# A change to a kernel

A Trainium2 kernel in Tile. Each change is traced through the code before it is run; then its result is given, and at the end why.

## The inputs

From the reference program:

~~~python
D_MODEL = 1024
BATCH = 1
SEQ = 512
DEPTH = 1
LN_EPS = 1e-5
RMS_EPS = 1e-6
GLA_HEADS = 4
GLA_DK = D_MODEL // 2
GLA_DV = D_MODEL
GLA_HK = GLA_DK // GLA_HEADS
GLA_HV = GLA_DV // GLA_HEADS
GLA_GATE_RANK = 16
GLA_TAU = 16.0
GLA_CHUNK = 64
MLA_HEADS = 8
MLA_Q_RANK = 384
MLA_KV_RANK = 256
MLA_NOPE = 128
MLA_ROPE = 64
MLA_V = 128
MLA_QK = MLA_NOPE + MLA_ROPE
ROPE_THETA = 10000.0
Q_BLOCK = 128
D_FF = 4 * D_MODEL
N_BRANCH = 2
DEEPNORM_ALPHA = (2.0 * DEPTH) ** 0.25
DEEPNORM_BETA = (8.0 * DEPTH) ** -0.25
IN_SPLITS = (GLA_DK, GLA_DK, GLA_DV, GLA_DV, GLA_GATE_RANK, MLA_Q_RANK, MLA_KV_RANK + MLA_ROPE, N_BRANCH * D_MODEL)
D_IN = sum(IN_SPLITS)
kernel_name = 'hybrid_gla_mla_deepnorm_block'
~~~

The reference program's inputs, by name, type and shape:

~~~text
x: float32 [1, 512, 1024]
positions: int32 [1, 512]
ln_in_g: float32 [1024]
ln_in_b: float32 [1024]
w_in: float32 [1, 1024, 5840]
w_gla_a2: float32 [1, 16, 512]
b_gla_a2: float32 [1, 512]
gla_norm_g: float32 [1, 1024]
w_o_gla: float32 [1, 1024, 1024]
q_a_norm_g: float32 [1, 384]
w_q_b: float32 [1, 384, 1536]
kv_a_norm_g: float32 [1, 256]
w_kv_b: float32 [1, 256, 2048]
w_o_mla: float32 [1, 1024, 1024]
b_gate: float32 [1, 2048]
w_out: float32 [1, 1024, 1024]
ln1_g: float32 [1, 1024]
ln1_b: float32 [1, 1024]
w_ff1: float32 [1, 1024, 4096]
w_ff2: float32 [1, 4096, 1024]
ln2_g: float32 [1, 1024]
ln2_b: float32 [1, 1024]
~~~

## The kernel

This version passes the check below. Parts that the changes do not touch are left out, as marked.

~~~python
import math
from contextlib import ExitStack
import numpy as np
import concourse.bass as bass
import concourse.tile as tile
from concourse import mybir
from concourse._compat import with_exitstack
F32 = mybir.dt.float32
F32R = mybir.dt.float32r
BF = mybir.dt.bfloat16
I32 = mybir.dt.int32
U8 = mybir.dt.uint8
# ... lines 13 to 15 left out
P = 128
T = 512
D = 1024
NT = T // P
# ... lines 20 to 22 left out
GH = 4
HV = 256
# ... lines 25 to 28 left out
ROPE = 64
HQ = NOPE + ROPE
DFF = 4 * D
ALPHA = 2.0 ** 0.25
C_Q, C_K, C_V, C_R, C_A, C_G = 0, 512, 1024, 2048, 3072, 3792
# ... lines 34 to 36 left out
LKR = 656
# ... lines 38 to 46 left out
def tile_hybrid_block(ctx: ExitStack, tc: tile.TileContext, I, out, dbg=None):
# ... lines 48 to 50 left out
    pa = ctx.enter_context(tc.tile_pool(name="pa", bufs=32))
    pb = ctx.enter_context(tc.tile_pool(name="pb", bufs=22))
# ... lines 53 to 62 left out
    def A(shape, dt=F32, n="a"):
        tag, bufs = ("C", 8) if n in TAG_C else (n, TAG_W[n]) if n in TAG_W else ("A", 24)
        return pa.tile(shape, dt, tag=tag, bufs=bufs, name=nm(n))
    def B(shape, dt=F32, n="b"):
        return pb.tile(shape, dt, tag="B", name=nm(n))
# ... lines 68 to 72 left out
    def MM(n="mm"):
        return pm.tile([P, T], F32, tag="mm", name=nm(n))
# ... lines 75 to 79 left out
    vtt = nc.vector.tensor_tensor
    vts = nc.vector.tensor_scalar
    stt = nc.vector.scalar_tensor_tensor
    gtt = nc.gpsimd.tensor_tensor
    mm = nc.tensor.matmul
    def bcast_row(name):
        t = A([P, D], F32, "bc")
        src = I[name]
        nc.scalar.dma_start(t, bass.AP(tensor=src.tensor, offset=src.offset, ap=[[0, P], [1, D]]))
        return t
    def split(src, hi, lo, scale=None):
        if scale is None:
            act(hi, src, AF.Copy)
            return vtt(lo, src, f(hi), op=ALU.subtract)
        else:
            act(hi, src, AF.Copy, scale=scale)
            return stt(lo, src, scale, f(hi), op0=ALU.mult, op1=ALU.subtract)
# ... lines 97 to 100 left out
        for tt in tts:
# ... lines 102 to 113 left out
    stream = []
# ... lines 115 to 117 left out
    def plan(name, c0, n, k_lo=0, k_hi=None, heads=None, res=False, per=2, parts=1):
        w = I[name]
        K = w.shape[0] // P
        k_hi = K if k_hi is None else k_hi
        idx = []
        for k0 in range(k_lo, k_hi, per):
            nk = min(per, k_hi - k0)
            if heads is None:
                src = w.rearrange("(k p) n -> p k n", p=P)
                dmas = [(slice(0, nk), src[:, k0:k0 + nk, c0:c0 + n], None)]
            else:
                hw, h0, nh = heads
                src = w.rearrange("(k p) (h c) -> p k h c", p=P, c=hw)
                cw, np_ = n // nh // parts, n // parts
                dmas = [((kk, slice(i * np_, (i + 1) * np_)), src[:, k0 + kk, h0:h0 + nh, c0 + i * cw:c0 + (i + 1) * cw], cw)
                        for kk in range(nk) for i in range(parts)]
            idx.append(len(stream))
            stream.append({"dmas": dmas, "nk": nk, "n": n, "res": res})
        return {"idx": idx, "nk": k_hi - k_lo, "per": per}
# ... lines 137 to 150 left out
    def pump(i):
        fetch(i + 1 + DMA_AHEAD)
        while st["spl"] < min(len(stream), i + 2 + SPLIT_AHEAD):
# ... lines 154 to 156 left out
            nk, n = e["nk"], e["n"]
# ... lines 158 to 180 left out
    def spawn(g):
        active.append(g)
        return g
# ... lines 184 to 192 left out
    def finish(*gs):
        while any(g in active for g in gs):
            for g in list(active):
                if g in gs:
                    step(g)
    def part(x, i, c):
        return x[i][:, c] if isinstance(x, tuple) else x[:, i, c]
    def gemm_fm(pl, xs, n, evac, width=None, toks=slice(0, T), accs=None, guard=None):
        na = n // P
        accs = accs or [MM() for _ in range(na)]
        for k in range(pl["nk"]):
            hi, lo = weights(pl, k)
            xh, xl = part(xs[k], 0, toks), part(xs[k], 1, toks)
            first, last = k == 0, k == pl["nk"] - 1
            for a in range(na):
                c = slice(a * P, (a + 1) * P)
                o = accs[a][:, toks]
                mm(o, hi[:, c], xh, start=first, stop=False)
                mm(o, hi[:, c], xl, start=False, stop=False)
                mm(o, lo[:, c], xh, start=False, stop=last)
            if not last:
                tick(width)
        if guard:
            guard()
        if evac is not None:
# ... lines 218 to 223 left out
    def gemm_tm(pls, xs, n, evac, width=None, tts=range(NT), guard=None, ks=None, accs=None, new=None, fine=False):
        accs = {} if accs is None else accs
        ticks = [0]
        share = n <= 256 and len(pls) == 1 and len(tts) == NT
        nk = pls[0]["nk"]
        for k in ks or range(nk):
            ws = [weights(pl, k) for pl in pls]
            first, last = k == 0, k == nk - 1
            for tt in tts:
                c = slice(tt * P, (tt + 1) * P)
                xh, xl = xs[k][:, 0, c], xs[k][:, 1, c]
                for j, (hi, lo) in enumerate(ws):
                    if first:
                        if share and tt % 2:
                            accs[tt, j] = accs[tt - 1, j][:, 256:]
                        else:
                            accs[tt, j] = (new or MM)()
                    o = accs[tt, j][:, :n]
                    opens = first and not (share and tt % 2)
                    mm(o, xh, hi[:, :n], start=opens, stop=False, skip_group_check=share)
                    mm(o, xh, lo[:, :n], start=False, stop=False, skip_group_check=share)
                    mm(o, xl, hi[:, :n], start=False, stop=last, skip_group_check=share)
                ticks[0] += 1
                if fine is True or fine and ticks[0] % fine == 0:
                    tick(width)
            if not last and not fine:
                tick(width)
        if evac is None:
            return accs
        if guard:
            guard()
        todo = [(tt, j) for tt in tts for j in range(len(pls))]
        for i, (tt, j) in enumerate(todo):
            evac(tt, j, accs[tt, j])
            if i == len(todo) // 2 - 1:
                pump(pls[-1]["idx"][-1] + 1)
        tick(width)
    HOMES = "wwrawarawawawa"
    half = LAT // 2
    PL = {}
    for i in range(2):
        PL["lat", i] = plan("w_in", C_A + i * half, half, res=True)
# ... lines 266 to 289 stand in the diff
    FMO = (("11", 0), ("21", 1), ("t1", 2), ("22", 5), ("t2", 3), ("t3", 6), ("t4", 4))
    HELD = (("21", "f1"), ("21", "g0"), ("22", "g0"))
    ORDER = {"g0": ("11", "t1", "t2", "22", "t3", "21", "t4")}
    UNITS = {"g0": ("w_in", C_G, 2), "g1": ("w_in", C_G + D, 2), "f1": ("w_ff1", 3 * D, 2)}
    def plan_src(key, seq, homes):
        PL[key] = []
        for n, op in enumerate(seq):
            PL[key].append(len(stream))
            stream.append({"src": lambda q=(key, op): WQ[q], "nk": 2, "n": T, "res": False, "ahead": 2,
                           "home": homes[n % len(homes)]})
    def u_src(key, i, j, g):
        name, c0, gs = UNITS[key]
        src = I[name].rearrange("(k p) n -> p k n", p=P)
        c0 += (j * gs + g) * 256
        return src[:, i:8:2, c0:c0 + 256]
    def u_sum(key, a, to, g, x, new=None):
        src = WQ[key, (a, g)]
        t = WQ[key, (to, g)] = src if new is None else new
        with tc.issue_after(st["lo"].ins):
            vtt(t, src, x, op=ALU.add)
    def plan_unit(*seq):
        for key, op in seq:
            for g in range(UNITS[key][2]):
                PL[key, op, g] = len(stream)
                e = {"nk": 4, "n": 256, "res": False}
                if op[0] != "t" and (op, key) not in HELD:
                    e["dmas"] = [(slice(0, 4), u_src(key, int(op[0]) - 1, int(op[1]) - 1, g), None)]
                else:
                    e["src"] = lambda q=(key, (op, g)): WQ[q]
                    if key == "g0" and op in ("t1", "t2"):
                        e["ahead"], e["home"] = 2, "wr"[g]
                if op == ("t1" if key == "g0" else "22"):
                    e["post"] = lambda raw, q=(key, "t1", "t2", g): u_sum(*q, WQ[q[0], ("22", q[3])] if q[0] == "g0" else raw)
                    if key == "f1":
                        e["post2"] = lambda raw, q=(key, "12", "t3", g): u_sum(*q, raw)
                elif op == "t2":
                    e["post2" if key == "f1" else "post"] = lambda raw, q=(key, "t2", "t4", g): u_sum(*q, WQ[q[0], ("21", q[3])])
                stream.append(e)
    GATES = [("g0", op) for op in ORDER["g0"][:-1]] + [("g1", "11"), ("g0", "t4")] + [("g1", op) for op, _ in FMO[1:]]
    plan_unit(*GATES)
    plan_qr(0)
    PL["yg", 0] = plan("w_o_gla", 0, T)
    def plan_pair(pr):
        PL["qn", pr] = plan("w_q_b", 0, 2 * P, heads=(HQ, 2 * pr, 2))
        PL["kn", pr] = plan("w_kv_b", 0, 2 * P, heads=(2 * P, 2 * pr, 2))
        PL["mv", pr] = plan("w_kv_b", P, 2 * P, heads=(2 * P, 2 * pr, 2))
    plan_pair(0)
    plan_qr(1)
    PL["yg", 1] = plan("w_o_gla", T, T)
# ... lines 339 to 341 left out
    for mb in range(2):
        PL["ym", mb] = plan("w_o_mla", mb * T, T)
    for key in (("yg", 1), ("ym", 0), ("ym", 1)):
        for i in PL[key]["idx"]:
            stream[i]["fine"] = True
    def plan_zip(key, specs):
        pls = [{"idx": [], "nk": 8, "per": 2} for _ in specs]
        for k0 in range(0, 8, 2):
            for j, (name, c0, kb, res) in enumerate(specs):
                pls[j]["idx"] += plan(name, c0, T, kb + k0, kb + k0 + 2, res=res)["idx"]
        PL[key] = pls
    plan_zip("out", [("w_out", 0, 0, True), ("w_out", T, 0, True)])
    FC = 4
    F1 = [((0, 4), (4, 2), (6, 2))] + [tuple((b, 2) for b in range(0, 8, 2))] * 2 + [()]
# ... lines 356 to 358 left out
    for ci in range(FC):
        nb = 8
        for b, w in F1[ci]:
            PL["f1", ci, b] = plan("w_ff1", (fb + b) * P, w * P, res=(ci == 0 and b == 0), per=8 // w)
# ... lines 363 to 368 left out
    def ln_rows(src, dst, mv, on_act=False, behind=None):
# ... lines 370 to 385 left out
    def ln_transpose(rows, g, b, outs, hf, alt=False, n="h0"):
# ... lines 387 to 407 left out
    hT = []
    def ln_in0():
        behind = None
        for tt in range(2):
            behind = ln_rows(xt[tt], xt[tt], mvin[:, tt, :], on_act=tt == 0, behind=behind)
        yield from ln_transpose(xt, g_in, b_in, hT, 0, alt=True)
# ... lines 414 to 418 left out
    for dst, c0, n in ((cb[:, :n0], 0, n0), (masks[:, T - P:], n0, P), (cb[:, n0:], n0 + P, 32)):
# ... lines 420 to 443 left out
        for tt in range(NT):
# ... lines 445 to 466 left out
        vtt(tmp, src, cs, op=ALU.mult)
# ... lines 468 to 472 left out
        def e(a, j, ps):
            if lat[a] is None:
                lat[a] = A([P, LAT], F32, "lat")
            if (a + i) % 2 == 0:
                nc.vector.tensor_copy(lat[a][:, i * half:(i + 1) * half], ps[:, :half])
            else:
                act(lat[a][:, i * half:(i + 1) * half], ps[:, :half], AF.Copy)
# ... lines 480 to 489 left out
    def rms_T(c0, n, g, outs, rest):
        ss = S([P, NT], F32, "ss")
        for tt in range(NT):
# ... lines 493 to 496 left out
        rs = S([P, NT], F32, "rs")
        gtt(rs, ss, mhalf[:, :NT], op=ALU.pow)
        yield
        for tt in range(NT):
            vts(lat[tt][:, c0:c0 + n], lat[tt][:, c0:c0 + n], rs[:, tt:tt + 1], None, op0=ALU.mult)
        yield
        for k in range(n // P):
            p = PX()
            for tt in range(NT):
                nc.tensor.transpose(p[:, tt * P:(tt + 1) * P], lat[tt][:, c0 + k * P:c0 + (k + 1) * P], ident)
            yield
            o = A([P, 2, T], F32R, "latT")
            split(p, o[:, 0, :], o[:, 1, :], scale=g[:, k:k + 1])
            outs.append(o)
            rest.append(DR([P, 2, T], "latd"))
            nc.sync.dma_start(rest[-1], f(o))
    t_ln = [None]
    def latents():
        p = PX()
        for tt in range(NT):
            nc.tensor.transpose(p[:16, tt * P:(tt + 1) * P], lat[tt][:, 0:16], ident)
        act(wa, wa2, AF.Copy)
        vtt(wa[64:80], wa2[64:80], f(wa[64:80]), op=ALU.subtract)
        act(aT, wa2, AF.Copy, scale=0.0)
        yield
        for i in (0, 2):
            act(aT[32 * i:32 * i + 16], p[:16, :], AF.Copy)
        at = B([16, T], F32, "at")
# ... lines 525 to 528 left out
        for h in range(GH):
            z = PX()
            mm(z, wa[:, h * P:(h + 1) * P], aT, start=True, stop=True)
# ... lines 532 to 534 left out
            vts(g, z, bga[:, h:h + 1], 0.0, op0=ALU.add, op1=ALU.min)
            azs.append(az)
            GL.append(g)
            if h % 2 == 1:
                yield
        with tc.issue_after(last.ins):
            for h in range(GH):
                last = act(azs[h], azs[h], AF.Exp, scale=-1.0)
        yield
        with tc.issue_after(last.ins):
            for h in range(GH):
                last = act(azs[h], azs[h], AF.Ln, bias=1.0)
        t_ln[0] = last
        for h in range(GH):
            gtt(GL[h], GL[h], azs[h], op=ALU.subtract)
        yield
    def latents2():
# ... lines 552 to 556 left out
        for tt in range(NT):
            src = lat[tt][:, LKR:LKR + ROPE]
            vtt(kt1[:, tt], src, cs2[:, tt], op=ALU.mult)
            vtt(kt2[:, tt, 0:32], src[:, 32:64], sn2[:, tt, 0:32], op=ALU.mult)
            vtt(kt2[:, tt, 32:64], src[:, 0:32], sn2[:, tt, 32:64], op=ALU.mult)
        vtt(kr, kt1, kt2, op=ALU.add)
        yield
        yield from rms_T(LKV, KVR, kvg, ckT, ckd)
        ckT.clear()
        KK = A([P, 2, T], F32R, "KK")
        nc.gpsimd.memset(f(KK[ROPE:, 1, :]), 0.0)
        p = PX()
        for tt in range(NT):
            nc.tensor.transpose(p[:ROPE, tt * P:(tt + 1) * P], kr[:, tt], ident)
        yield
        for i in range(2):
            act(KK[i * ROPE:(i + 1) * ROPE, 0, :], p[:ROPE], AF.Copy)
        vtt(KK[:ROPE, 1, :], p[:ROPE], f(KK[:ROPE, 0, :]), op=ALU.subtract)
        KKs.append(KK)
    def lr(t2, s):
        v = t2[:, 0, :]
# ... lines 578 to 619 stand in the diff
            for p in range(4):
                t = B([P, 2, 256], F32R, "xr")
# ... lines 622 to 638 stand in the diff
            if n + 1 < len(RW) and RW[n + 1][1] not in nat:
                x_load(RW[n + 1][1])
            if ph in nat:
                i, h = nat[ph]
                x = [tuple(hT[2 * p + i][:, w, 256 * h:256 * h + 256] for w in range(2)) for p in range(4)]
            else:
# ... lines 645 to 660 stand in the diff
                    if (hf, pp) in RT:
                        tick(None)
            if ph in (0, 3, 2):
                for t in range(2):
# ... lines 665 to 679 stand in the diff
    def gla_levels(h):
        qk = QK[h]
        QK[h] = None
        rp = A([P, 2, T], F32, "rp")
        act(rp[:, 1, :], GL[h], AF.Copy)
        nc.gpsimd.memset(rp[:, 0, :], 0.0)
        SD = B([P, NT, P], F32, "SD")
        SDf = SD.rearrange("p t i -> p (t i)")
        s128 = s256 = None
        def advance(s):
            Rv, Pv = pairs(rp[:, 0, :], s), pairs(rp[:, 1, :], s)
            n = T // (2 * s)
            gtt(Rv[:, :, 0, :], Rv[:, :, 0, :], Pv[:, :, 1, s - 1:s].to_broadcast([P, n, s]), op=ALU.add)
            gtt(Pv[:, :, 1, :], Pv[:, :, 1, :], Pv[:, :, 0, s - 1:s].to_broadcast([P, n, s]), op=ALU.add)
        def vec(s):
            E = B([P, T], F32, "E")
            for w in range(2):
                act(pairs(E, s)[:, :, w, :], pairs(rp[:, w, :], s)[:, :, w, :], AF.Exp, scale=1.0 / 16.0)
            M = B([P, T], F32, "M")
            vtt(pairs(M, s), pairs(E, s), lr(qk, s), op=ALU.mult)
# ... lines 700 to 702 left out
        def take(s, p):
            nonlocal s128, s256
            if s <= 64:
                n, m = 64 // s, rows(s)
                mk = lmask[:m, LEVELS.index(s), :].rearrange("p (n s) -> p n s", s=s)
# ... lines 708 to 711 left out
            elif s == 128:
                s128 = B([P, 2, 2, P], F32R, "s128")
                split(p[:, :256].rearrange("p (a b) -> p a b", b=P), s128[:, 0], s128[:, 1])
            else:
                s256 = A([P, 2, 2, 2 * P], F32R, "s256")
                split(p.rearrange("p (a b) -> p a b", b=256), s256[:, 0], s256[:, 1])
        q1 = B([P, NT, 64], F32, "q1")
        act(q1, pairs(rp[:, 1, :], 1)[:, :, 1, :], AF.Exp, scale=1.0 / 16.0)
        xs = [B([P, 2, 192], F32, "x1") for _ in range(2)]
        for i in range(2):
            t2 = slice(2 * i * P, 2 * (i + 1) * P)
            act(xs[i][:, :, :P], qk[:, 1, t2].rearrange("p (t i) -> p t i", i=P), AF.Copy)
            vtt(xs[i][:, :, P:], q1[:, 2 * i:2 * i + 2, :],
                qk[:, 1, t2].rearrange("p (t n two) -> p t n two", t=2, two=2)[:, :, :, 1], op=ALU.mult)
# ... lines 726 to 728 left out
        for i in range(2):
            p = PX()
            for t in range(2):
                c = slice((2 * i + t) * P, (2 * i + t + 1) * P)
                mm(p[:, t * 192:(t + 1) * 192], qk[:, 0, c], xs[i][:, t, :], start=True, stop=True)
            px1.append(p)
# ... lines 735 to 737 left out
        for i, p in enumerate(px1):
            pt = p[:, :384].rearrange("p (t c) -> p t c", c=192)
            d = SD[:, 2 * i:2 * i + 2, :]
            vtt(d, pt[:, :, :P], ident[:, None, :].to_broadcast([P, 2, P]), op=ALU.mult)
# ... lines 742 to 744 left out
        while s < T:
            p = PX()
            if s <= 64:
                for tt in range(NT):
                    c = slice(tt * P, (tt + 1) * P)
                    mm(p[:rows(s), tt * 64:(tt + 1) * 64].rearrange("p (n s) -> p n s", s=s),
                       M[:, tt * P:tt * P + rows(s)], pairs(M[:, c], s)[:, :, 1, :], start=True, stop=True)
            elif s == 128:
                for i in range(2):
                    mm(p[:, i * P:(i + 1) * P], M[:, 2 * i * P:(2 * i + 1) * P],
                       M[:, (2 * i + 1) * P:(2 * i + 2) * P], start=True, stop=True)
            else:
                for j in range(2):
                    mm(p[:, j * 256:(j + 1) * 256], M[:, j * P:(j + 1) * P], M[:, 256:], start=True, stop=True)
            if prev is not None:
                take(*prev)
            prev = (s, p)
            s *= 2
            if s < T:
                M = vec(s)
            yield
        sd = A([P, 2, NT, P], F32R, "sd")
        act(sd[:, 0], SD, AF.Copy)
        gtt(sd[:, 1], SD, f(sd[:, 0]), op=ALU.subtract)
        take(*prev)
# ... lines 770 to 776 stand in the diff
            if i == j:
                return sd[:, w, i, :]
# ... lines 779 to 785 stand in the diff
            if i % 2 == 0:
# ... lines 787 to 795 stand in the diff
                yield
        vts(ss, ss, 4.0 / HV, 4.0 * RMS_EPS, op0=ALU.mult, op1=ALU.add)
        rs = S([P, NT], F32, "grs")
        gtt(rs, ss, mhalf[:, :NT], op=ALU.pow)
        yield
# ... lines 801 to 807 stand in the diff
            p = PX()
            for tt in range(NT):
                nc.tensor.transpose(p[:, tt * P:(tt + 1) * P], og[tt // 2][:, tt % 2, kk * P:(kk + 1) * P], ident)
            yield
            o = A([P, 2, T], F32R, "ogT")
            split(p, o[:, 0, :], o[:, 1, :], scale=glg[:, k:k + 1])
            ogT[k] = o
    omT = [None] * MH
    STAG = 3
    QS = [None] * MH
    scale = HQ ** -0.5
    tabs = []
    def tables():
        tab = A([P, 2, T], F32, "tab")
        for i, (src, c0) in enumerate(((cs2, 0), (sn2, 32))):
            p, w = PX(), B([P, NT, 4, 32], F32, "tabw")
            act(w, src[:, :, None, c0:c0 + 32].to_broadcast([P, NT, 4, 32]), AF.Copy)
            for tt in range(NT):
                nc.tensor.transpose(p[:, tt * P:(tt + 1) * P], w[:, tt].rearrange("p a b -> p (a b)"), ident)
            act(tab[:, i], p, AF.Copy)
        tabs.append(tab)
    def mla_qr(g):
# ... lines 830 to 832 left out
        ps = []
        def ev_qr(a, p):
            ps.append(p)
# ... lines 836 to 839 left out
            for i, (x, y, op) in enumerate(((ps[0], ps[1], ALU.subtract), (ps[1], ps[0], ALU.add))):
                t1 = B([P, T], F32, "rt1")
                t2 = B([P, T], F32, "rt2")
                with tc.issue_after(st["lo"].ins):
                    vtt(t1, x, cos, op=ALU.mult)
                    vtt(t2, y, sin, op=ALU.mult)
                    vtt(t1, t1, t2, op=op)
                q2 = [B([P, T], F32R, "q2") for _ in range(2)]
                split(t1, *q2, scale=scale)
                parts.append(q2)
# ... lines 850 to 857 left out
    def mla_pair(pr):
# ... lines 859 to 861 left out
        def ev_v(a, j, ps):
            t = B([P, 2, 256], F32R, "mv")
            split(ps[:, :256], t[:, 0, :], t[:, 1, :])
            vt[a] = t
        def ev_n(dst, sc):
            def e(a, ps):
                dst[a] = A([P, 2, T], F32R, "qn")
                split(ps, dst[a][:, 0, :], dst[a][:, 1, :], scale=sc)
            return e
        gemm_fm(PL["qn", pr], qlT, 256, ev_n(qn, scale))
        gemm_fm(PL["kn", pr], ckT, 256, ev_n(kn, None))
        return ([spawn(mla_head(2 * pr + a, a, qn[a], kn[a], vt)) for a in range(2)],
                lambda guard=None: gemm_tm([PL["mv", pr]], ckT, 256, ev_v, guard=guard))
    def mla_head(h, hl, qn, kn, vt):
        for _ in range((0 if h == MH - 1 else STAG) * hl):
# ... lines 877 to 880 left out
        for i in range(NT):
# ... lines 882 to 893 left out
            else:
                mm(o, qn[:, 0, c], kn[:, 0, :n], start=True, stop=False)
                mm(o, qn[:, 0, c], kn[:, 1, :n], start=False, stop=False)
                mm(o, qn[:, 1, c], kn[:, 0, :n], start=False, stop=False)
                mm(o, qs[:, c], KK[:, 0, :n], start=False, stop=False)
                mm(o, qs[:, c], KK[:, 1, :n], start=False, stop=True)
            Pm = P02[:, :P] if i == 0 else P02[:, P:] if i == 2 else B([P, T], F32, "Pm")
            mx = S([P, 1], F32, "mx")
            nc.vector.tensor_tensor_reduce(Pm[:, :n], o, masks[:, T - n:], scale=-1.0, scalar=3e38,
                                           op0=ALU.add, op1=ALU.min, accum_out=mx)
            sme = S([P, 1], F32, "sme")
            act(Pm[:, :n], Pm[:, :n], AF.Exp, scale=-1.0, bias=mx, accum_out=sme)
            nc.vector.reciprocal(sme, sme)
            vts(Pm[:, :n], Pm[:, :n], sme, None, op0=ALU.mult)
            Ps.append(Pm)
            if i != 0:
                yield
        PT = [A([P, 2, T], F32R, "PT0"), A([P, 2, T], F32R, "PT1"), B([P, 2, 256], F32R, "PT2")]
        plan_t = ([(i, 0, i) for i in range(4)], [(i - 1, 1, i) for i in range(1, 4)] + [(3, 3, 3)],
                  [(i - 2, 2, i) for i in range(2, 4)])
        for b, (pl, pt) in enumerate(zip(plan_t, PT)):
# ... lines 915 to 918 left out
            split(p[:, :n], pt[:, 0, :], pt[:, 1, :])
# ... lines 920 to 922 left out
        while vt[NT - 1] is None:
            yield
        o = PX()
        for j in range(NT):
            c = slice(hl * P, (hl + 1) * P)
            vh, vl = vt[j][:, 0, c], vt[j][:, 1, c]
            if j == 0:
                ph, pl, od = PT0[:, 0, :], PT0[:, 1, :], o
            elif j == 1:
                ph, pl, od = PT1[:, 0, :384], PT1[:, 1, :384], o[:, 128:]
            elif j == 2:
# ... lines 934 to 936 left out
            mm(od, vh, ph, start=j == 0, stop=False)
            mm(od, vh, pl, start=False, stop=False)
            mm(od, vl, ph, start=False, stop=j == NT - 1)
        yield
        om = A([P, 2, T], F32R, "omT")
        st["om"] = split(o, om[:, 0, :], om[:, 1, :])
        omT[h] = om
    def ln_in1():
# ... lines 945 to 954 left out
        yield from ln_transpose(xt, g_in, b_in, hT, 1, alt=False)
    hsd = []
    def h_early():
        for _ in range(0):
            yield
        Xs = []
        for p in range(4):
            raw = [B([P, T], F32, "hraw") for _ in range(2)]
            for i in range(2):
                h = hT[2 * p + i]
                vtt(raw[i], f(h[:, 0]), f(h[:, 1]), op=ALU.add)
            a11, a12, a21, a22 = raw[0][:, :256], raw[1][:, :256], raw[0][:, 256:], raw[1][:, 256:]
            X = [B([P, 2, 256], F32, "hx") for _ in range(2)]
            vtt(X[0][:, 0], a21, a22, op=ALU.subtract)
            vtt(X[0][:, 1], X[0][:, 0], a11, op=ALU.subtract)
            vtt(X[1][:, 0], a12, X[0][:, 1], op=ALU.add)
# ... lines 971 to 978 stand in the diff
                xs = [B([P, 2, 256], F32R, "hs") for _ in range(2)]
                split(x, *xs)
                for w in range(2):
                    nc.sync.dma_start(d[:, :, w], f(xs[w]))
                yield
    t_ln1 = spawn(ln_in1())
    t_prep = None
    for hf in range(2):
# ... lines 987 to 1000 stand in the diff
    finish(t_prep, t_lat)
    lv = [False] * GH
    def lane_levels():
        for h in range(GH):
            yield from gla_levels(h)
            lv[h] = True
    def lane_out():
        for h in range(GH):
            yield from gla_out(h)
    t_lv, t_out = spawn(lane_levels()), spawn(lane_out())
    def levels_upto(h):
# ... lines 1012 to 1021 stand in the diff
            for i in range(2):
                h = srcs[2 * p + i]
                vtt(raw[:, i], f(part(h, 0, slice(0, T))), f(part(h, 1, slice(0, T))), op=ALU.add)
            yield
            a11, a12, a21, a22 = raw[:, 0, :256], raw[:, 1, :256], raw[:, 0, 256:], raw[:, 1, 256:]
            X = A([P, 4, 256], F32, "hx")
            vtt(X[:, 0], a21, a22, op=ALU.subtract)
            vtt(X[:, 1], X[:, 0], a11, op=ALU.subtract)
            vtt(X[:, 2], a12, X[:, 1], op=ALU.add)
            vtt(X[:, 3], a11, a21, op=ALU.subtract)
            yield
            o = {0: (0, 0), 1: (1, 0), 4: (1, 1)}
            o = {ph: tuple(part(srcs[2 * p + i], w, slice(256 * h, 256 * h + 256)) for w in range(2))
                 for ph, (i, h) in o.items()}
            xs = new()
            for i in range(2):
                xh, xl = xs[i]
                split(X[:, 2 * i:2 * i + 2], xh, xl)
                o[(2, 5)[i]], o[(3, 6)[i]] = (xh[:, 0], xl[:, 0]), (xh[:, 1], xl[:, 1])
            yield
            ops.append(o)
    def u_load(key, op, dma=nc.sync.dma_start):
        for g in range(UNITS[key][2]):
            t = WQ[key, (op, g)] = A([P, 4, 256], F32, "wq")
            dma(t, u_src(key, *{"21": (1, 0), "22": (1, 1)}.get(op, (0, 1)), g))
            if op[0] == "t":
                nc.gpsimd.dma_start(t, u_src(key, *{"t1": (0, 0), "t3": (1, 1)}[op], g), accum_op=ALU.add)
    def unit(key, ops, evac, after=None, pb=None):
        bank, e1, e5, u2 = {}, {}, {}, {}
        def prod(op):
            ph = dict(FMO)[op]
            opens = ph in (0, 2, 1)
            for g in range(UNITS[key][2]):
                bk = ("a" if ph in (0, 3, 6, 4) else "b" if ph in (2, 5) else "c", g)
                if ph == 1 and key == "g0":
                    bank[bk] = bank["b", g]
                elif opens:
                    bank[bk] = (PX if ph == 1 else (pb or MM) if ph == 2 else MM)()
                o, it = bank[bk], PL[key, op, g]
                pump(it)
                hi, lo = stream[it]["w"]
                for k in range(4):
                    while len(ops) <= k or ph not in ops[k]:
                        tick(3)
                    xh, xl = ops[k][ph]
                    for a in range(2):
                        c = slice(a * P, (a + 1) * P)
                        oa = o[:, a * 256:(a + 1) * 256]
                        mm(oa, hi[:, k, c], xh, start=opens and k == 0 and a == 0, stop=False, skip_group_check=True)
                        mm(oa, hi[:, k, c], xl, start=False, stop=False, skip_group_check=True)
                        mm(oa, lo[:, k, c], xh, start=False, stop=k == 3, skip_group_check=True)
                    if k%2:
                        tick(3)
                if ph == 0:
                    e1[g] = B([P, T], F32, "e1")
                    act(e1[g], o, AF.Copy)
                elif ph == 1:
                    vtt(e1[g], o, e1[g], op=ALU.add)
                    evac(0, 0, g, e1[g], True)
                elif ph == 2:
                    e5[g] = B([P, T], F32, "e5")
                    act(e5[g], o, AF.Copy)
                elif ph == 3:
                    u2[g] = B([P, T], F32, "u2")
                    act(u2[g], o, AF.Copy)
                if ph == (5 if key == "g0" else 3):
                    vtt(u2[g], bank["b", g], u2[g], op=ALU.subtract)
# ... lines 1089 to 1092 left out
                elif ph == 4:
                    evac(0, 1, g, o, False)
            if after:
                after(op)
        return prod
    def gemm_unit(key, ops, evac, after=None):
        prod = unit(key, ops, evac, after)
        for op, _ in FMO:
            prod(op)
    gt = [None] * NK
    def gate(br, m, ps, tk):
        if gt[m] is None:
            gt[m] = A([P, 2, T], F32, "gt")
        act(gt[m][:, br, tk], ps, AF.Tanh, scale=0.5, bias=hbg[:, br * NK + m:br * NK + m + 1])
    def ev_gate(j, i, g, ps, _):
        for a in range(2):
            gate(1, 4 * j + 2 * g + a, ps[:, a * 256:(a + 1) * 256], slice(256 * i, 256 * i + 256))
    def ev_gate0(j, i, g, ps, _):
        for a in range(2):
            gate(0, 4 * j + 2 * g + a, ps[:, a * 256:(a + 1) * 256], slice(256 * i, 256 * i + 256))
    hops = []
    def h_load():
        for p in range(4):
            o = {0: (0, 0), 1: (1, 0), 4: (1, 1)}
            hops.append({ph: tuple(part(hT[2 * p + i], w, slice(256 * h, 256 * h + 256)) for w in range(2))
                         for ph, (i, h) in o.items()})
        for x, ph in enumerate((2, 3, 5, 6)):
            for p in range(4):
                t = B([P, 2, 256], F32R, "sh")
                nc.sync.dma_start(f(t), hsd[p][x // 2][:, x % 2])
                hops[p][ph] = (t[:, 0], t[:, 1])
            yield
    u_load("g0", "t1")
    u_load("g0", "22")
    u_load("g0", "t3")
# ... lines 1128 to 1134 stand in the diff
            u_load("g0", "21")
        if op == "t1":
            u_load("g1", "t1")
    def after(op):
        if op == "11":
            u_load("g1", "t3")
            u_load("g1", "21")
        if op in ("t2", "t4"):
            for outs, rest in {"t2": ((qlT, qld),), "t4": ((ckT, ckd),)}[op]:
                for d in rest:
                    outs.append(A([P, 2, T], F32R, "latT"))
                    nc.sync.dma_start(f(outs[-1]), d)
    prods = {"g0": unit("g0", hops, ev_gate0, after0), "g1": unit("g1", hops, ev_gate, after)}
    for key, op in GATES:
        prods[key](op)
        if op == "t4" and key == "g0":
            finish(*t_gla)
    hT = hops = None
    def y_gla(mb):
        def ev_y(a, ps):
            g = gt[mb * 4 + a]
            stt(g[:, 0, :], g[:, 0, :], 1.0, ps, op0=ALU.add, op1=ALU.mult)
        gemm_fm(PL["yg", mb], ogT, T, ev_y)
    mT = []
    def y_mla(mb, guard=None):
        def ev_y2(a, ps):
            g = gt[mb * 4 + a]
            stt(g[:, 1, :], g[:, 1, :], 1.0, ps, op0=ALU.add, op1=ALU.mult)
            vtt(g[:, 0, :], g[:, 0, :], g[:, 1, :], op=ALU.add)
            m = A([P, 2, T], F32R, "mT")
            st["om"] = split(g[:, 0, :], m[:, 0, :], m[:, 1, :], scale=0.5)
            mT.append(m)
        gemm_fm(PL["ym", mb], omT_lazy, T, ev_y2, guard=guard)
    class Lazy:
        def __getitem__(self, h):
            while omT[h] is None:
# ... lines 1171 to 1181 left out
    t1, mv = mla_pair(1)
    mv(lambda: finish(*t0))
    t2, mv = mla_pair(2)
    mv(lambda: finish(*t1))
    t3, mv = mla_pair(3)
    mv(lambda: finish(*t2))
    y_mla(0)
    res = []
    def residual():
        for tt in range(NT):
            t = A([P, D], F32, "res")
            nc.sync.dma_start(t, I["x"][tt * P:(tt + 1) * P, :])
            res.append(t)
# ... lines 1195 to 1197 left out
        act(bg, bg, AF.Copy, scale=ALPHA)
        act(bb, bb, AF.Copy, scale=ALPHA)
        yield
        while len(mT) < NK:
            yield
        for tt in range(NT):
            t = res[tt]
            with tc.issue_after(st["om"].ins):
                stt(t, t, mvin[:, tt, 0:1], bg, op0=ALU.subtract, op1=ALU.mult)
                stt(t, t, mvin[:, tt, 1:2], bb, op0=ALU.mult, op1=ALU.add)
            yield
    def ev_res(a, j, ps):
        vtt(res[a][:, j * T:(j + 1) * T], ps, res[a][:, j * T:(j + 1) * T], op=ALU.add)
    acc01 = {}
    t_res = spawn(residual())
    def out_early():
        gemm_tm(PL["out"], mT, T, None, tts=(0, 1), ks=range(4), accs=acc01, new=PX)
    y_mla(1, out_early)
    h1T = []
    def ln1(hf):
        for tt in (2 * hf, 2 * hf + 1):
            mv = S([P, 2], F32, "mv")
            ln_rows(res[tt], res[tt], mv)
        yield
        for k, _ in enumerate(ln_transpose(res, ln1g, ln1b, h1T, hf, n="h1")):
# ... lines 1223 to 1241 left out
        for tt in range(NT):
# ... lines 1243 to 1246 left out
    def ln2(tt, bst=None, end=None):
# ... lines 1248 to 1257 left out
        for src, c in ((r[:, :w], slice(0, w)), (r[:, w:] if end is None else end, slice(w, D))):
# ... lines 1259 to 1272 left out
    def win_sums(ci):
# ... lines 1274 to 1278 left out
        for hf in range(2):
            q12 = WQ.pop((("f2", ci), ("12", hf)))
            t1 = WQ[("f2", ci), ("T1", hf)] = A([P, 2, T], F32, "T1")
# ... lines 1282 to 1286 left out
            t2 = WQ[("f2", ci), ("T2", hf)] = A([P, 2, T], F32, "T2")
# ... lines 1288 to 1306 left out
    def win_f2(ci, hid):
        bank = {}
        for n, (op, hf, ph) in enumerate(WIN):
# ... lines 1310 to 1326 left out
            if n in (5, 6):
                t2, q21 = WT.pop((ci, n - 5))
# ... lines 1329 to 1352 left out
    class Halves:
        def __init__(self, ts, j, g, a):
            self.ts, self.j, self.g, self.a = ts, j, g, a
        def __getitem__(self, ix):
            _, w, c = ix
# ... lines 1358 to 1361 left out
    hops, t_h1 = [], []
# ... lines 1363 to 1367 left out
    WT = {}
# ... lines 1369 to 1459 left out
def _host(inputs):
    arrays = {n: np.ascontiguousarray(np.asarray(inputs[n]).reshape(s)) for n, s in _FLAT.items()}
    def cols(name):
# ... lines 1463 to 1492 left out
~~~

## The check

Each version is built for the chip and then run in the instruction-level simulator with its race detector on. The run must end, and the outputs must be finite and agree with the reference within bounds. A version can fail by a data race, a semaphore race, a deadlock, NaN or inf, wrong values, a read of memory that it has not written, or a refusal by the build. The simulator fills memory that was never written with NaN and refuses most reads of bytes that still belong to an earlier tile. Tile gives a tile its slot at its first write; tiles of one tag take their slots in the order in which the code first writes them, while other ready work may be reordered; a deadlock over slots is found when the kernel is built. The race detector takes semaphore waits and drains, with what follows from them, as order. Queue order serves between TensorE's matmuls and transposes, except in the row-tile case below; on another engine it does not order a compute instruction's write after an earlier compute instruction's read, whatever the distance. It also counts as data races, when nothing orders them, two engines on one PSUM bank and 32-partition quadrant, reads included; two matmuls from different row tiles of one tiling mode into one bank and quadrant; and two Pool instructions in which different Q7 cores both read or both write the same 16 partitions, the cores being counted from each operand's start partition. A wait on an engine's compute instruction covers its earlier compute instructions. Most reads of SBUF or PSUM bytes last written under another tensor's name are refused, padding included.

## Change 1, to the kernel above

~~~diff
--- before.py
+++ after.py
@@ -266,24 +266,25 @@
     PL["q"] = plan("w_in", C_Q, T)
     PL["k"] = plan("w_in", C_K, T)
     WQ = {}
-    RY, RT, RA4 = (4, 4, 2, 2, 1, 2, 2), ((0, 0), (1, 0), (1, 1)), "t1"
+    RT, RA4 = ((0, 0), (1, 0), (1, 1)), "t1"
+    RY = {"r": (1, 1, 1, 1, 1, 1, 1), "v": (4, 4, 2, 2, 1, 2, 2)}
     RW = (("11", 0), ("21", 1), ("t2", 3), ("t1", 2), ("t3", 6), ("22", 5), ("t4", 4))
-    def r_src(op, hf):
+    COL = {"r": C_R, "v": C_V}
+    def tm_src(key, op, hf):
         i, j = int(op[0]) - 1, int(op[1]) - 1
-        c0 = C_R + j * T
+        c0 = COL[key] + j * T
         return I["w_in"].rearrange("(k p) n -> p k n", p=P)[:, 4 * hf + i:4 * hf + i + 3:2, c0:c0 + T]
-    PL["v", 0] = plan("w_in", C_V, T)
-    PL["r"] = []
-    for op, _ in RW:
-        for hf in range(2):
-            PL["r"].append(len(stream))
-            e = {"nk": 2, "n": T, "res": False, "ahead": 2, "home": "wwwwrwrwrwwwrw"[2 * RW.index((op, _)) + hf]}
-            if op[0] == "t":
-                e["src"] = lambda q=("r", op, hf): WQ[q]
-            else:
-                e["dmas"] = [(slice(0, 2), r_src(op, hf), None)]
-            stream.append(e)
-    PL["v", 1] = plan("w_in", C_V + T, T)
+    for key in ("r", "v"):
+        PL[key] = []
+        for n, (op, _) in enumerate(RW):
+            for hf in range(2):
+                PL[key].append(len(stream))
+                e = {"nk": 2, "n": T, "res": False, "ahead": 2, "home": "wwwwrwrwrwwwrw"[2 * n + hf]}
+                if op[0] == "t":
+                    e["src"] = lambda q=(key, op, hf): WQ[q]
+                else:
+                    e["dmas"] = [(slice(0, 2), tm_src(key, op, hf), None)]
+                stream.append(e)
     def plan_qr(g):
         PL["qr", g] = plan("w_q_b", NOPE, 4 * ROPE, heads=(HQ, 4 * g, 4), parts=2)
     HOME = {"w": ("whi", "wlo"), "r": ("wraw", "wraw"), "a": ("xh", "xl")}
@@ -578,42 +579,36 @@
         return bass.AP(tensor=v.tensor, offset=v.offset, ap=[v.ap[0], [2 * s, T // (2 * s)], [T + s, 2], [1, s]])
     def pairs(v, s):
         return v.rearrange("p (n two s) -> p n two s", two=2, s=s)
-    Vh = [None] * GH
-    Rg = [None] * GH
+    Vt = {(j, i): None for j in range(2) for i in range(2)}
+    Rg = {(j, i): None for j in range(2) for i in range(2)}
+    vn, rgn = [0, 0], [0, 0]
     ogT = [None] * NK
-    def proj_v(hp, guard=None):
-        hs = (2 * hp, 2 * hp + 1)
-        def e(a, j, ps):
-            for i, h in enumerate(hs):
-                if Vh[h] is None:
-                    Vh[h] = (A([P, NT, HV], F32R, "vh"), A([P, NT, HV], F32R, "vl"))
-                split(ps[:, i * HV:(i + 1) * HV], Vh[h][0][:, a, :], Vh[h][1][:, a, :])
-        gemm_tm([PL["v", hp]], hT, T, e, guard=guard, fine=3)
-    def silu(j, a, ps):
-        th = B([P, T], F32, "th")
-        act(th, ps, AF.Tanh, scale=0.5)
-        for i in range(2):
-            h = 2 * j + i
-            if Rg[h] is None:
-                Rg[h] = A([P, NT, HV], F32, "rg")
-            stt(Rg[h][:, a, :], th[:, i * HV:(i + 1) * HV], 1.0, ps[:, i * HV:(i + 1) * HV],
-                op0=ALU.add, op1=ALU.mult)
-            rgn[h] += 1
-    rgn = [0] * GH
-    def r_acc(to, op):
+    def tm_acc(key, to, op):
         for hf in range(2):
-            nc.gpsimd.dma_start(WQ["r", to, hf], r_src(op, hf), accum_op=ALU.add)
-    def r_load(to):
+            nc.gpsimd.dma_start(WQ[key, to, hf], tm_src(key, op, hf), accum_op=ALU.add)
+    def tm_load(key, to):
         for hf in range(2):
-            t = WQ["r", to, hf] = A([P, 2, T], F32, "wq")
-            nc.sync.dma_start(t, r_src("12", hf))
-    def r_prep():
-        for (fn, *args), wait in zip(((r_load, "t2"), (r_acc, "t2", "11"), (r_load, "t1"), (r_acc, "t2", "22"), (r_load, "t3"),
-                                      (r_acc, "t1", "11"), (r_acc, "t3", "22")), RY):
-            fn(*args)
+            t = WQ[key, to, hf] = A([P, 2, T], F32, "wq")
+            nc.sync.dma_start(t, tm_src(key, "12", hf))
+    def tm_prep(key):
+        for (fn, *args), wait in zip(((tm_load, "t2"), (tm_acc, "t2", "11"), (tm_load, "t1"), (tm_acc, "t2", "22"),
+                                      (tm_load, "t3"), (tm_acc, "t1", "11"), (tm_acc, "t3", "22")), RY[key]):
+            fn(key, *args)
             for _ in range(wait):
                 yield
-    def proj_r():
+    def silu(j, a, src):
+        th = B([P, T], F32, "th")
+        act(th, src, AF.Tanh, scale=0.5)
+        if Rg[j, a // 2] is None:
+            Rg[j, a // 2] = A([P, 2, T], F32, "rg")
+        stt(Rg[j, a // 2][:, a % 2, :], th, 1.0, src, op0=ALU.add, op1=ALU.mult)
+        rgn[j] += 1
+    def v_split(j, a, src):
+        if Vt[j, a // 2] is None:
+            Vt[j, a // 2] = (A([P, 2, T], F32R, "vh"), A([P, 2, T], F32R, "vl"))
+        split(src, *[t[:, a % 2, :] for t in Vt[j, a // 2]])
+        vn[j] += 1
+    def proj_tm(key, put):
         bank, e, xs = {}, {}, {}
         def x_load(ph):
             xs[ph] = []
@@ -622,17 +617,17 @@
                 x = (2, 3, 5, 6).index(ph)
                 nc.sync.dma_start(f(t), hsd[p][x // 2][:, x % 2])
                 xs[ph].append((t[:, 0], t[:, 1]))
-        def r_out(ph, bank, e):
+        def out(ph, bank, e):
             for t in range(2):
                 a, b = bank["a", t], bank["b", t]
                 if ph == 4:
-                    silu(0, 2 + t, a)
+                    put(0, 2 + t, a)
                 else:
                     o, x, y, op, j, tt = {1: (0, b, e.get((0, t)), ALU.add, 0, t), 6: (2, e.get((2, t)), a, ALU.subtract, 1, 2 + t),
                                           5: (3, b, e.get((3, t)), ALU.subtract, 1, t)}[ph]
                     vtt(e[o, t], x, y, op=op)
                     yield
-                    silu(j, tt, e[o, t])
+                    put(j, tt, e[o, t])
                 yield
         nat = {0: (0, 0), 1: (1, 0), 4: (1, 1)}
         for n, (op, ph) in enumerate(RW):
@@ -645,16 +640,16 @@
                 x = xs.pop(ph)
             opens = ph in (0, 1, 2)
             for hf in range(2):
-                it = PL["r"][2 * n + hf]
+                it = PL[key][2 * n + hf]
                 pump(it)
                 hi, lo = stream[it]["w"]
                 for pp in range(2):
                     xh, xl = x[2 * hf + pp]
                     for t in range(2):
-                        key = ("a" if ph in (0, 3, 6, 4) else "b", t)
+                        bk = ("a" if ph in (0, 3, 6, 4) else "b", t)
                         if ph in (0, 1) and not hf and not pp:
-                            bank[key] = MM()
-                        o, c = bank[key], slice(t * P, (t + 1) * P)
+                            bank[bk] = MM()
+                        o, c = bank[bk], slice(t * P, (t + 1) * P)
                         mm(o, xh[:, c], hi[:, pp], start=opens and not hf and not pp, stop=False, skip_group_check=True)
                         mm(o, xh[:, c], lo[:, pp], start=False, stop=False, skip_group_check=True)
                         mm(o, xl[:, c], hi[:, pp], start=False, stop=hf == 1 and pp == 1, skip_group_check=True)
@@ -665,15 +660,13 @@
                     e[ph, t] = B([P, T], F32, "er")
                     act(e[ph, t], bank["b" if ph == 2 else "a", t], AF.Copy)
             else:
-                spawn(r_out(ph, bank, e))
+                spawn(out(ph, bank, e))
                 if ph in (4,):
                     finish(active[-1])
             if op == RA4:
-                r_acc4()
-    def r_acc4():
-        for hf in range(2):
-            WQ["r", "t4", hf] = WQ["r", "t2", hf]
-        r_acc("t4", "21")
+                for hf in range(2):
+                    WQ[key, "t4", hf] = WQ[key, "t2", hf]
+                tm_acc(key, "t4", "21")
     SS = [None] * GH
     def rows(s):
         return P - s if s >= 32 else P
@@ -770,7 +763,7 @@
         SS[h] = (sd, s128, s256)
         yield
     def gla_out(h):
-        while SS[h] is None or Vh[h] is None or rgn[h] < NT:
+        while SS[h] is None or vn[h // 2] < NT or rgn[h // 2] < NT:
             yield
         sd, s128, s256 = SS[h]
         def blk(j, i, w):
@@ -779,7 +772,8 @@
             if j // 2 == i // 2:
                 return s128[:, w, j // 2, :]
             return s256[:, w, j, (i - 2) * P:(i - 1) * P]
-        vh, vl = Vh[h]
+        cols = slice(h % 2 * HV, (h % 2 + 1) * HV)
+        vh, vl = [[Vt[h // 2, jj // 2][w][:, jj % 2, cols] for jj in range(NT)] for w in range(2)]
         ss = S([P, NT], F32, "gss")
         ps = []
         for i in range(NT):
@@ -787,9 +781,9 @@
                 ps.append(PX())
             o = ps[i // 2][:, (i % 2) * HV:(i % 2 + 1) * HV]
             for j in range(i + 1):
-                mm(o, blk(j, i, 0), vh[:, j, :], start=j == 0, stop=False)
-                mm(o, blk(j, i, 0), vl[:, j, :], start=False, stop=False)
-                mm(o, blk(j, i, 1), vh[:, j, :], start=False, stop=j == i)
+                mm(o, blk(j, i, 0), vh[j], start=j == 0, stop=False)
+                mm(o, blk(j, i, 0), vl[j], start=False, stop=False)
+                mm(o, blk(j, i, 1), vh[j], start=False, stop=j == i)
             sq = B([P, HV], F32, "osq")
             act(sq, o, AF.Square, accum_out=ss[:, i:i + 1])
             if i >= 1:
@@ -801,7 +795,7 @@
         og = [B([P, 2, HV], F32, "og") for _ in range(2)]
         for i in range(NT):
             o = ps[i // 2][:, (i % 2) * HV:(i % 2 + 1) * HV]
-            stt(og[i // 2][:, i % 2, :], o, rs[:, i:i + 1], Rg[h][:, i, :], op0=ALU.mult, op1=ALU.mult)
+            stt(og[i // 2][:, i % 2, :], o, rs[:, i:i + 1], Rg[h // 2, i // 2][:, i % 2, cols], op0=ALU.mult, op1=ALU.mult)
         yield
         for kk in range(2):
             k = 2 * h + kk
@@ -971,8 +965,6 @@
             vtt(X[1][:, 1], a11, a21, op=ALU.subtract)
             Xs.append(X)
             yield
-        for _ in range(5):
-            yield
         for p, X in enumerate(Xs):
             hsd.append([DR([P, 2, 2, 256], "hsd") for _ in range(2)])
             for d, x in zip(hsd[p], X):
@@ -987,14 +979,14 @@
         if hf == 1:
             finish(t_ln1)
             t_prep = spawn(prep())
-            t_rp = spawn(r_prep())
+            t_rp = spawn(tm_prep("r"))
         def lat_guard():
             finish(t_ln1)
             st["gates"] = st["h0"]
         for i in range(2):
             gemm_tm([PL["lat", i]], hT, half, ev_lat(i), tts=(2 * hf, 2 * hf + 1), guard=lat_guard if i and not hf else None)
+    t_he = spawn(h_early())
     t_lat = spawn(latents())
-    t_he = spawn(h_early())
     gemm_fm(PL["q"], hT, T, ev_q)
     t_lat2 = spawn(latents2())
     gemm_fm(PL["k"], hT, T, ev_k)
@@ -1012,10 +1004,10 @@
         while not lv[h]:
             step(t_lv)
     WID[0] = 4
-    proj_v(0)
     finish(t_he, t_rp)
-    proj_r()
-    finish(t_lat2)
+    t_vp = spawn(tm_prep("v"))
+    proj_tm("r", silu)
+    finish(t_lat2, t_vp)
     def op_sums(srcs, new, ops):
         for p in range(4):
             raw = A([P, 2, T], F32, "hraw")
@@ -1128,7 +1120,8 @@
     def g_start():
         levels_upto(1)
         spawn(h_load())
-    proj_v(1, g_start)
+    proj_tm("v", v_split)
+    g_start()
     t_gla = [t_lv, t_out]
     def after0(op):
         if op == "11":
~~~

### Trace

1. Hunks in order.
 - Plans: `r_src` becomes `tm_src(key, ...)`. `PL["v",0]`/`PL["v",1]` give way to a 14-entry `PL["v"]` after `PL["r"]`.
 - Projections: `proj_v`, `r_*` and `proj_r` become `tm_*` and `proj_tm(key, put)`. `Vh`/`Rg` per head become `Vt`/`Rg` keyed (column half, token pair), with counters `vn`, `rgn`. Tiles touched: vh, vl, rg, wq (from `A`), xr, er (from `B`); PSUM tag mm.
 - `gla_out`: new wait and new operand slices.
 - `h_early` loses five yields and is spawned before `latents`.
 - `tm_prep("v")` is spawned before the r projection and finished after it. The v projection follows it in the form that r already had, and `g_start` runs after it.

2. Stream order. The plan now runs q, k, r (14), v (14), then gates. Consumption is `gemm_fm(PL["q"])`, `gemm_fm(PL["k"])`, `proj_tm("r")`, `proj_tm("v")`, gates. The orders agree, and each `pump(it)` uses `PL[key][2 * n + hf]`, so n=0 gives 0,1; n=3 gives 6,7; n=6 gives 12,13. The home string has 14 letters, so index `2 * n + hf` stays within 0..13. The default arguments in `lambda q=(key, op, hf)` bind `key`, `op` and `hf`, the loop variables that the lambda needs.

3. Does the name `key` collide? Inside `proj_tm` the old local `key` for banks is now `bk`, and `bk` is used in all three places. `WQ[key, "t4", hf] = WQ[key, "t2", hf]` therefore sees "r" or "v". No stale tuple remains in the printed lines.

4. Source columns. `COL["v"]` is 1024, and j=0,1 gives 1024..1535 and 1536..2047. That is exactly `C_V` up to `C_R`. Rows `4 * hf + i : 4 * hf + i + 3 : 2` give k = 0,2 for i=0, hf=0 and 5,7 for i=1, hf=1. The split is the one r already had, so `hT[2 * p + i]` pairs with it.

5. Who writes `WQ["v", ...]` before a split reads it? `tm_prep("v")` writes t2, t1 and t3, adds with `accum_op`, and `finish(t_lat2, t_vp)` completes it before `proj_tm("v")`. The early reader would be the last r pumps looking ahead: r entry 13 reaches the first v entries, which are "11" and "21" (DMA), while t2 is v entry 4. The bodies of `fetch` and of the split are left out, so the look-ahead constant is not printed. The entry's `"ahead": 2` is consistent with stopping before entry 4. For r the gap after k is likewise four DMA entries, and `finish(t_he, t_rp)` stands before the pass.

6. t4 of v. It aliases t2 and adds block "21" after op "t1", while t2 was split at entries 4,5. The accumulate writes a tile whose earlier reader is traced; Tile draws that write-after-read. The preceding adds into t2 are writes of the same tile, so the accumulates wait for one another. The Trainium skill's DMA page warns that accumulates beside another access lose writes unless a semaphore wait separates them; same-tile dependencies supply that wait.

7. Algebra and destinations. `out` gives: ph 1 to j=0, tt 0,1; ph 6 to j=1, tt 2,3; ph 5 to j=1, tt 0,1; ph 4 to j=0, tt 2,3. Every (j, a) is put once, so `vn` becomes [4, 4]. `Vt[j, a // 2]` at `a % 2` covers two token tiles of 512 columns. Head h reads half h // 2 at `h % 2 * HV`: h=0 columns 0..255 of half 0, h=3 columns 256..511 of half 1. `jj` runs 0..3 with the same mapping. `Rg[h // 2, i // 2][:, i % 2, cols]` matches. Shapes are [P, 256], as before.

8. Are the reads filled? `gla_out` waits for `vn[h // 2] < NT or rgn[h // 2] < NT` to be false, and each counter rises after the instruction that fills its tile is traced. With four increments per half, all four token tiles exist. No unwritten read follows.

9. Operand legality. `split(src, ...)` has src in PSUM for ph 4 and in SBUF ("er") otherwise; `act` reads it, and `vtt` takes at most one PSUM tensor. `silu` uses `stt` with th in SBUF and src once, so again at most one PSUM input. Neither form reaches GpSimd. The F32R tiles are written by ScalarE and VectorE, as before.

10. PSUM bank b. ph 1 fills it, `out(1)` reads it, and ph 2 reopens it with start. The reads must be traced before ph 2's first matmul. `out(1)` needs three steps to trace both reads: `vtt`, put, `vtt`. Phase 3 has three ticks, from `RT`. With `WID[0] = 4`, could the added `t_vp` push `out` out of the served set? In the r pass the active set holds `t_lv`, `t_out`, `t_vp`, perhaps `t_lat2`, then `out`. If `t_lat2` has ended before `out` is spawned, `out` is the fourth; if not, the fifth. The body of `tick` is left out, and so are some lines of `latents2`, so neither the serving rule nor the count is settled. In the v pass both `t_lat2` and `t_vp` are finished, so `out` comes third. This stays an open risk, not a finding.

11. Slots. Vt, Rg and wq tiles are each 4 KiB per partition, as Vh, Rg and wq were, and the tile counts for V and Rg are unchanged (8 and 4). What lengthens is the wait: `gla_out(0)` cannot begin until ph 4 of v, so finished `sd`/`s256`/`s128` of several heads may be held, and six v weight tiles precede the g0 loads. The v weight tiles free as v's own matmul operands are split, without needing `gla_out`. A held `qk` is exchanged for `sd` and `s256`, so growth is about one slot per head. `TAG_C` and `TAG_W` are left out, so no total over the 24 slots can be formed. A cycle would need the Vt tiles to wait for `sd` of an earlier head; no printed line shows the pool full at that moment.

12. `hsd`. `h_early` runs earlier and without its pause, but it reads only `hT`, which `finish(t_ln1)` completes. `finish(t_he, t_rp)` stands before `proj_tm("r")`, whose `x_load` reads `hsd`. The v pass and `h_load` read it again with no new writer.

13. `g_start` after the v pass: `levels_upto(1)` steps until `lv[1]`, and `h_load` is spawned before the gates consume `hops`; `unit` ticks while `len(ops) <= k or ph not in ops[k]`. The old guard call has no other job in the printed lines.

14. Weighing: the indices, column blocks, weight sums and counters close. The riskiest new access is the v projection's reuse of bank b under added generators, closed in the v pass by `finish(t_lat2, t_vp)` but resting on the unseen `tick` in the r pass. Longer-held slots before `gla_out` come next, as a deadlock. Neither is shown by a printed line, so a pass is forecast with moderate confidence.

Verdict before the run: it passes the check (chance of passing: 60 in 100).

### Result

The version deadlocked.

~~~text
DeadlockException: Deadlock detected!
Tile vl_510_2265 (needed by I-2267, InstTensorTensor from kernel.py::93) is waiting for a slot of tag 'A' of pool 'pa' (bufs=24); all of that tag's slots are held by KK_246_1159, rg_287_1335, rg_348_1587, rg_366_1667, rg_370_1684, s256_307_1407, s256_384_1722, s256_454_2016, sd_306_1404, sd_383_1719, sd_453_2013, vh_433_1928, vh_489_2165, vh_504_2244, vh_509_2264, vl_434_1929, vl_490_2166, vl_505_2245, wq_372_1689, wq_373_1692, wq_374_1695, wq_375_1697, wq_376_1699, wq_377_1702.
Tile wraw_569_2515 (needed by I-2517, InstTensorTensor from kernel.py::165) is waiting for a slot of tag 'wraw' of pool 'pa' (bufs=3); all of that tag's slots are held by wraw_544_2395, wraw_545_2396, wraw_568_2514.
Tile whi_579_2605 (needed by I-2607, InstActivation from kernel.py::164) is waiting for a slot of tag 'whi' of pool 'pa' (bufs=2); all of that tag's slots are held by whi_514_2275, whi_557_2452.
If the tiles on a line above must be live at the same time, raise bufs= for their tag or give some of them another tag.
  line 1482, in kernel: with _tile.TileContext(nc, schedule_with_timeline_sim=True) as tc:
~~~

## Trying a fix

The first line of the message names the fault: `vl_510_2265` needs an `A` slot, and 24 are held: `KK`, four `rg`, four `vh`, three `vl`, three `sd`, three `s256`, six `wq`. The pass puts its last pair in phase 4, `put(0, 2 + t, a)`, so `vl_510` completes column half 0. Until then `vn[0] < NT` stops `gla_out(0)`, so no `sd`, `s256`, `rg` or V tile is released. The six `wq` follow `rg_370`: they are t1, 22 and t3 from the three `u_load("g0", ...)` calls, which stand before `proj_tm("v", v_split)`. The total needed is 25. The old `proj_v(0)` let head 0 drain earlier. The `wraw` and `whi` lines are likely consequences. A repair must keep an early g0 load out of the V pass; t3 is consumed latest.

~~~diff
--- before.py
+++ after.py
@@ -1117,5 +1117,4 @@
     u_load("g0", "t1")
     u_load("g0", "22")
-    u_load("g0", "t3")
     def g_start():
         levels_upto(1)
@@ -1123,4 +1122,5 @@
     proj_tm("v", v_split)
     g_start()
+    u_load("g0", "t3")
     t_gla = [t_lv, t_out]
     def after0(op):
~~~

Two `wq` tiles leave the list, so `vl_510` makes 23 of 24. `gla_out(0)` and `gla_out(1)` can then release `sd`, `s256` and half 0 of V and `rg` without a new `A` slot for their products. The t3 entries lie nine and ten places past the last v entry, as "21" does past "11", so look-ahead should not reach them unfilled. The risk is a later shortage, when the last head's `sd`, the gate tiles and all four outputs meet. Chance of passing: 66 in 100.

The patched version deadlocked.

~~~text
DeadlockException: Deadlock detected!
Tile wraw_650_3080 (needed by I-3081, InstDMACopy from kernel.py::149) is waiting for a slot of tag 'wraw' of pool 'pa' (bufs=3); all of that tag's slots are held by wraw_617_2867, wraw_624_2919, wraw_647_3048.
Tile og_575_2580 (needed by I-2582, InstTensorScalarPtr from kernel.py::798) is waiting for a slot of tag 'B' of pool 'pb' (bufs=22); all of that tag's slots are held by e1_542_2392, e1_553_2445, e5_566_2511, e5_572_2560, s128_450_1998, s128_517_2283, sh_527_2335, sh_528_2337, sh_529_2339, sh_530_2341, sh_532_2358, sh_533_2360, sh_534_2362, sh_535_2364, sh_538_2384, sh_539_2386, sh_540_2388, sh_541_2390, sh_547_2417, sh_548_2419, sh_549_2421, sh_550_2423.
Tile whi_608_2806 (needed by I-2808, InstActivation from kernel.py::164) is waiting for a slot of tag 'whi' of pool 'pa' (bufs=2); all of that tag's slots are held by whi_596_2720, whi_603_2762.
[cut]
~~~

### A second try, on top of the first

The first fault is gone: the printed part has no tag `A` line, though the message is cut, and tracing now reaches `og_575`, past `vl_510`. Another fault, which the first hid, shows in tag `B`. Its 22 slots are 16 `sh`, two `e1`, two `e5` and two `s128`. The `sh` tiles come from `h_load` and serve `g0` and `g1`; `unit` adds `e1`, `e5` and `u2`, two each, so the gates alone fill 22. With V complete only at the end of its pass, `gla_out` overlaps them and asks for `og`, while later heads hold `s128`. The order `proj_tm("v", v_split)`, `g_start()` sets this off. A repair must trace the outputs before the `sh` tiles. `out(5)` may still be pending after `finish(active[-1])`, so every active generator has to be finished, not `t_out` alone.

~~~diff
--- before.py
+++ after.py
@@ -1121,4 +1121,5 @@
         spawn(h_load())
     proj_tm("v", v_split)
+    finish(*active)
     g_start()
     u_load("g0", "t3")
~~~

Every `s128`, `osq` and `og` tile is now first written before any `sh`, so the gates meet a tag `B` that only their own 16 + 6 tiles fill. In `A` the sum after the outputs is smaller than with V, `rg`, `sd` and `s256` still held. New risks: head 0's outputs and the last head's levels compete for PSUM slots and for the 24 `A` slots, and a left-out generator might wait for something traced later. Chance of passing: 70 in 100.

The patched version passed the check.

The run confirms that both tags now suffice in the simulator; the patched version was not run on a chip. One reason given in the second try, that tracing "now reaches" `og_575`, proves nothing: the first message already names the later tiles `wraw_569` and `whi_579`. What shows the first fault gone is that only two `s128` tiles are held, `s128_450` of head 2 and `s128_517` of the last head, so heads 0 and 1 have run their products with half 0 of V complete. The word "must" in both tries is too strict as well, since the message itself offers more `bufs` or another tag. The tags of several tiles, `ogT` among them, depend on `TAG_C` and `TAG_W`, which are left out, so the later sums rest on the run and not on a count. It cures the fault by shortening the overlap of lifetimes, and gives up the tracing of head outputs between gate products, so the later `finish(*t_gla)` likely has nothing left. `finish(*active)` was tested only with the moved load. "Every active generator has to be finished" is not proven: it rests on `out(5)`, which "may" be pending. Another place to look is `h_load`: it loads four `sh` tiles a step, and all 16 are held when `og_575` waits.

## Why change 1 failed

A tile keeps its slot until the last instruction that uses it, and tiles of one tag are first written in code order. A consumer that starts only at a producer's end therefore adds its inputs to everything written before that end. `lane_levels` does not wait for `gla_out`, so it keeps adding `sd` and `s256` meanwhile. Before the change, heads 0 and 1 had their half of V before the r projection and could drain during the second half.

The second fault follows the same rule in the other pool. `gla_out` asks for `og_575` when all sixteen `sh` tiles are held, and those tiles stay for both `g0` and `g1`. At their peak the gates' own tiles fill all 22 slots, so a head that still holds `s128` or asks for `og` then has no room. Outputs traced among the gates are not wrong in themselves: the kernel before the change finishes `t_gla` only after `t4` of `g0`, and it passes.

On a chip. The build stops while the instructions are being ordered, so no program exists and nothing reaches a chip.

The trace in hindsight. Step 11 went wrong. It noticed that `sd` and `s256` would be held longer, then closed on "no total over the 24 slots can be formed" and "no printed line shows the pool full". It counted the six v `wq` tiles, which do free, and named the g0 loads without counting their six, from the `u_load` calls printed just above `proj_tm("v", v_split)`. Its "about one slot per head" was too low for this point: the message lists two for each of three heads and no `qk` in the tag. "Tile counts unchanged" was true, but lifetimes were not compared.

Step 13 looked at `g_start` for its functional use alone. It did not ask which tag `B` tiles of `gla_out` would still be wanted once `h_load` began, which the second message shows. The patched version traces the outputs first. Step 10's tick question has no part in either message as printed. Step 14 ranked the slots second and forecast a pass.

To carry over. When a change moves a producer so that its consumer starts only after the last of several tiles, add up all tiles of that tag alive at that last write, including prefetches issued earlier for work that comes later, and compare the sum with `bufs`. Then do the same for each tag that the delayed consumer itself uses, against the work that it now overlaps.
